# A change to a kernel

A Trainium2 kernel in Tile. Each change is traced through the code before it is run; then its result is given, and at the end why.

## The inputs

From the reference program:

~~~python
D_MODEL = 1024
BATCH = 1
SEQ = 512
DEPTH = 2
MIX_WIDTH = D_MODEL
CONV_WIDTH = MIX_WIDTH // 2
ATT_WIDTH = MIX_WIDTH - CONV_WIDTH
HEAD_DIM = 64
N_ATT_HEADS = ATT_WIDTH // HEAD_DIM
N_CONV_GROUPS = CONV_WIDTH // HEAD_DIM
CONV_K = 3
N_MEM = 256
N_XHEADS = 4
XHEAD_DIM = D_MODEL // N_XHEADS
D_FF = 2816
Q_BLOCK = 128
EPS = 1e-6
IN_COLS = 3 * CONV_WIDTH + 3 * ATT_WIDTH + N_ATT_HEADS
SPLITS = [CONV_WIDTH, 2 * CONV_WIDTH, 3 * CONV_WIDTH,
          3 * CONV_WIDTH + ATT_WIDTH, 3 * CONV_WIDTH + 2 * ATT_WIDTH,
          3 * CONV_WIDTH + 3 * ATT_WIDTH]
N_A_LAYERS = DEPTH // 2
N_B_LAYERS = DEPTH - N_A_LAYERS
QB = 128
DA_HEAD_DIM = 64
DA_HEADS = D_MODEL // (2 * DA_HEAD_DIM)
DA_QK = DA_HEADS * 2 * DA_HEAD_DIM
DA_V = DA_HEADS * 2 * DA_HEAD_DIM
DA_IN = 2 * DA_QK + DA_V + DA_V
LAMBDA_INIT = tuple(0.8 - 0.6 * math.exp(-0.3 * l) for l in range(N_A_LAYERS))
SB_HEAD_DIM = 64
SB_HEADS = D_MODEL // SB_HEAD_DIM
SB_W = SB_HEADS * SB_HEAD_DIM
def setup_inputs(seed=0):
    out = dict(first_inputs(seed))
    for name, value in second_inputs(seed + 1).items():
        if name != "x":
            out[name + "_2"] = value
    return out
def setup_inputs(seed=0):
    import zlib
    import numpy as np
    out = dict(_drawn_inputs(seed))
    spreads = {}
    factors = {'g_xattn': 4.27,
     'a_norm_2': 3.448,
     'a_q_norm_2': 8.0,
     'a_k_norm_2': 6.895,
     'a_lq1_2': 3.239,
     'a_subln_2': 5.957,
     'kv_norm_2': 7.131,
     'b_norm_2': 7.203}
    for name, (base, spread) in spreads.items():
        noise = np.random.default_rng([zlib.crc32(name.encode()), seed]).standard_normal(out[name].shape)
        drawn = base * np.exp(spread * noise) if base else spread * noise
        out[name] = __import__('jax').numpy.asarray(drawn.astype(out[name].dtype))
    for name, factor in factors.items():
        out[name] = (out[name] * factor).astype(out[name].dtype)
    return out
~~~

## The kernel

This version passes the check below.

~~~python
import numpy as np
from contextlib import ExitStack
import concourse.bass as bass
from concourse import mybir
from concourse._compat import with_exitstack
F32 = mybir.dt.float32
F32R = mybir.dt.float32r
I32 = mybir.dt.int32
AF = mybir.ActivationFunctionType
ALU = mybir.AluOpType
AX = mybir.AxisListType
PSUM = bass.MemoryType.PSUM
OVER = {}
P = 128
S = 512
D = 1024
KC = 8
NT = 4
DFF = 2816
GRP = (12, 10)
M = 256
EPS = 1e-6
NEG = -1e30
HD = 64
LAM0 = 0.2
C_MQ, C_MS, C_NTRI, C_NONE, C_TRI, C_ID2 = 0, 128, 256, 384, 512, 640
NCR = 768
C_ID, C_COS, C_SIN, C_SEL, C_NEGM, C_TOK = 0, 128, 160, 192, 200, 201
NCST = 205
def _constants():
    p = np.arange(P)[:, None]
    n = np.arange(P)[None, :]
    d = np.zeros((P, NCR), np.float32)
    d[:, C_MQ:C_MQ + P] = np.where(n > p, NEG, 0.0)
    d[:, C_MS:C_MS + P] = np.where(p >= n, NEG, 0.0)
    d[:, C_TRI:C_TRI + P] = p <= n
    d[:, C_ID2:C_ID2 + P] = p == n
    d[:, C_NTRI:C_NTRI + P] = np.where(p >= n, -1.0, 0.0)
    d[:, C_NONE:C_NONE + P] = -1.0
    c = np.zeros((P, NCST), np.float32)
    c[:, C_ID:C_ID + P] = p == n
    half = 8
    inv = np.power(np.float32(500000.0), -np.arange(half, dtype=np.float32) / half)
    ang = np.arange(S, dtype=np.float32)[:, None] * inv[None, :].astype(np.float32)
    for t in range(NT):
        c[:, C_COS + t * half:C_COS + (t + 1) * half] = np.cos(ang[t * P:(t + 1) * P])
        c[:, C_SIN + t * half:C_SIN + (t + 1) * half] = np.sin(ang[t * P:(t + 1) * P])
    for h in range(8):
        c[:, C_SEL + h] = ((np.arange(P) % 64) == h) | ((np.arange(P) % 64) == h + 8)
    c[:, C_NEGM] = -1.0 * (((np.arange(P) % 64) >= 8) & ((np.arange(P) % 64) < 16))
    for t in range(NT):
        c[:, C_TOK + t] = np.arange(P) % NT == t
    return c, d
def _cols(w):
    k, c = w.shape
    return w.reshape(k // P, P, c // P, P).transpose(2, 1, 0, 3).reshape(c // P, P, k)
def _down(w):
    out = []
    k0 = 0
    for g in GRP:
        h = g // 2
        for n in range(D // P):
            for s in range(2):
                r = w[(k0 + s * h) * P:(k0 + (s + 1) * h) * P, n * P:(n + 1) * P]
                out.append(r.reshape(h, P, P).transpose(1, 0, 2).ravel())
        k0 += g
    return np.concatenate(out)
def _rows(w):
    k, c = w.shape
    return w.reshape(4, 2, P, c // S, S).transpose(3, 0, 2, 1, 4).reshape(c // S, 4, P, 2 * S)
def _feat(x):
    t, d = x.shape
    return x.T.reshape(d // P, P, t).transpose(1, 0, 2)
def _vec(v):
    return v.reshape(-1, P).T
def _lay_out(i):
    a = {}
    a["x"] = _feat(i["x"][0])
    a["mem"] = _feat(i["mem"][0])
    for l in range(2):
        for f in ("ffn1", "ffn2"):
            a[f"{f}_gu{l}"] = _cols(i[f"w_{f}_gu"][l])
            a[f"{f}_dn{l}"] = _down(i[f"w_{f}_down"][l])
        w = i["w_mix_in"][l]
        a[f"mix_c{l}"] = _cols(w[:, :2560])
        a[f"mix_v{l}"] = _rows(w[:, 2560:3072])
        a[f"mix_o{l}"] = _cols(i["w_mix_out"][l])
        a[f"xq{l}"] = _cols(i["w_xq"][l])
        a[f"xk{l}"] = _cols(i["w_xkv"][l][:, :D])
        a[f"xv{l}"] = _rows(i["w_xkv"][l][:, D:])
        a[f"xo{l}"] = _cols(i["w_xo"][l])
    w = i["a_w_in_2"][0]
    a["da_r"] = _rows(w[:, :3 * D])
    a["da_g"] = _cols(w[:, 3 * D:])
    a["da_o"] = _rows(i["a_w_out_2"][0])
    a["sb_kv"] = _rows(i["w_kv_2"])
    a["sb_i"] = _rows(i["b_w_in_2"][0])
    a["sb_o"] = _rows(i["b_w_out_2"][0])
    cols, off = [], {}
    def put(name, v):
        off[name] = sum(c.shape[1] for c in cols)
        cols.append(v)
    def pad(v):
        z = np.zeros((P,) + v.shape[1:], np.float32)
        z[:v.shape[0]] = v
        return z
    for l in range(2):
        for n in ("g_ffn1", "g_mix", "g_xattn", "g_mem", "g_ffn2", "g_conv_out", "g_att_out"):
            put(f"{n}{l}", _vec(i[n][l]))
        for j in range(3):
            put(f"conv{l}{j}", _vec(i["w_conv"][l][j]))
        put(f"b_f{l}", pad(i["b_f"][l][:, None]))
        put(f"w_f{l}", i["w_mix_in"][l][:, 3072:].reshape(KC, P, 8).transpose(1, 0, 2).reshape(P, 64))
    put("g_final", _vec(i["g_final"]))
    put("a_norm", _vec(i["a_norm_2"][0]))
    put("kv_norm", _vec(i["kv_norm_2"]))
    put("b_norm", _vec(i["b_norm_2"][0]))
    put("subln", _vec(i["a_subln_2"][0]))
    for n in ("lq1", "lk1", "lq2", "lk2"):
        put(n, pad(i[f"a_{n}_2"][0][:, None]))
    put("q_norm", np.broadcast_to(i["a_q_norm_2"][0][None], (P, HD)))
    put("k_norm", np.broadcast_to(i["a_k_norm_2"][0][None], (P, HD)))
    a["vec"] = np.concatenate(cols, axis=1)
    a["cst"], a["cstr"] = _constants()
    return {n: np.ascontiguousarray(v) for n, v in a.items()}, off
@with_exitstack
def body(ctx: ExitStack, tc, A, off, out):
    nc = tc.nc
    pool = lambda name, bufs, **k: ctx.enter_context(tc.tile_pool(name=name, bufs=bufs, **k))
    cp = pool("cp", 1)
    sp = pool("sp", 1)
    wp = pool("wp", 4)
    mp = pool("mp", 4)
    vp = pool("vp", 2)
    pp = pool("pp", 1, space=PSUM)
    phase = ExitStack()
    ph = phase.enter_context(tc.tile_pool(name="ph", bufs=1))
    uid = [0]
    def nm(s):
        uid[0] += 1
        return f"{s}_{uid[0]}"
    BUFS = {"xs": 16, "y": 9, "tf": 3, "tb": 2, "rb": 2, "w": 4}
    PHASE = {"s": 13, "st": 8, "es": 6, "p0": 2, "pr": 4, "ta": 2, "v": 2}
    BUFS.update(OVER)
    def slot(tag="s", dt=F32R, name=None):
        if tag == "ta" and tag not in PHASE:
            tag = "tb"
        if tag in PHASE:
            return ph.tile([P, S], dt, tag=tag, name=nm(name or tag), bufs=PHASE[tag])
        return sp.tile([P, S], dt, tag=tag, name=nm(name or tag), bufs=BUFS[tag])
    def tmp(tag="tf", name=None):
        return slot(tag, F32, name)
    def bank(tag, n, name=None):
        return pp.tile([P, S], F32, tag=tag, name=nm(name or tag), bufs=n)
    TRB = OVER.get("TRB", 2)
    def mm_bank(name=None):
        return bank("mm", 4, name)
    def sc_bank(name=None):
        return bank("sc", 2, name)
    def tr_bank(name=None):
        return bank("tr", TRB, name)
    def mx_bank(name=None):
        return bank("mm", 4, name)
    def pv_bank(name=None):
        return bank("tr" if TRB == 2 else "pv", TRB, name)
    def small(n, dt=F32, c="n"):
        return mp.tile([P, n], dt, tag=f"{c}{n}", name=nm("m"), bufs=8 if n <= 8 else 6)
    V = nc.vector
    SC = nc.scalar
    TE = nc.tensor
    def f(x):
        return x.bitcast(F32)
    X = [cp.tile([P, S], F32, name=f"X{k}") for k in range(KC)]
    vec = cp.tile([P, A["vec"].shape[1]], F32, name="vec")
    cst = cp.tile([P, NCST], F32, name="cst")
    cstr = cp.tile([P, NCR], F32R, name="cstr")
    early = []
    def load_unit(src, nb):
        raw = wp.tile([P, 1024], F32, tag="raw", name=nm("raw"), bufs=3)
        nc.sync.dma_start(raw[:, :nb * P], src)
        return raw
    SC.preload_act_table_set("silu_and_others")
    nc.sync.dma_start(vec, A["vec"])
    nc.sync.dma_start(X[0], A["x"][:, 0, :])
    early.append(load_unit(A["ffn1_gu0"][0], KC))
    for k in range(1, KC):
        nc.sync.dma_start(X[k], A["x"][:, k, :])
    nc.sync.dma_start(cst, A["cst"])
    def load_cstr():
        for a in range(0, NCR, S):
            n = min(S, NCR - a)
            raw = tmp("ta")
            nc.sync.dma_start(raw[:, :n], A["cstr"][:, a:a + n])
            V.tensor_copy(cstr[:, a:a + n], raw[:, :n])
    onesr = cp.tile([P, P], F32R, name="onesr")
    V.tensor_scalar(onesr, cst[:, C_ID:C_ID + P], 0.0, 1.0, ALU.mult, ALU.add)
    ident = cst[:, C_ID:C_ID + P]
    ones = f(onesr)
    identr = cstr[:, C_ID2:C_ID2 + P]
    maskq = cstr[:, C_MQ:C_MQ + P]
    masks = cstr[:, C_MS:C_MS + P]
    ntri = cstr[:, C_NTRI:C_NTRI + P]
    nones = cstr[:, C_NONE:C_NONE + P]
    tri = cstr[:, C_TRI:C_TRI + P]
    def vc(name, k=0, n=1):
        o = off[name] + k
        return vec[:, o:o + n]
    def split(src, scale=1.0, tags=("s", "s"), name="sp"):
        hi, lo = slot(tags[0], name=name + "h"), slot(tags[1], name=name + "l")
        split_to(hi, lo, src, scale)
        return hi, lo
    def split_to(hi, lo, src, scale=1.0):
        SC.activation(hi, src, AF.Copy, scale=scale)
        if isinstance(scale, float) and scale == 1.0:
            V.tensor_tensor(lo, src, f(hi), ALU.subtract)
        else:
            V.scalar_tensor_tensor(lo, src, scale, f(hi), ALU.mult, ALU.subtract)
    def mm3(ps, l, r, start, stop):
        TE.matmul(ps, l[0], r[0], start=start, stop=False)
        TE.matmul(ps, l[0], r[1], start=False, stop=False)
        TE.matmul(ps, l[1], r[0], start=False, stop=stop)
    lo_eng = [V]
    def unit(src, nb, gain=None):
        raw = early.pop(0) if early else load_unit(src, nb)
        parts = []
        for a in range(0, nb, 4):
            n = min(4, nb - a) * P
            hi = wp.tile([P, S], F32R, tag="wh", name=nm("wh"), bufs=BUFS["w"])
            lo = wp.tile([P, S], F32R, tag="wl", name=nm("wl"), bufs=BUFS["w"])
            if gain is None:
                SC.activation(hi[:, :n], raw[:, a * P:a * P + n], AF.Copy)
                lo_eng[0].tensor_tensor(lo[:, :n], raw[:, a * P:a * P + n], f(hi[:, :n]), ALU.subtract)
            else:
                split_to(hi[:, :n], lo[:, :n], raw[:, a * P:a * P + n], gain(a // 4))
            parts.append((hi, lo))
        def block(k, n=1):
            hl = parts[k // 4]
            c = k % 4 * P
            return [t[:, c:c + n * P] for t in hl]
        return block
    def proj(src, n, xs, N=S, name=None):
        w = unit(src[n], KC)
        ps = mm_bank(name)
        for k in range(KC):
            mm3(ps[:, :N], w(k), [t[:, :N] for t in xs[k]], k == 0, k == KC - 1)
        return ps
    def group(src, xs, done, nt=NT, tok=False, gain=None, us=range(4)):
        ps = [mm_bank() if t < 3 else mx_bank() for t in range(nt)]
        for u in us:
            w = unit(src[u], KC, gain and (lambda j: gain(2 * u + j)))
            order = [(j, t) for j in range(2) for t in range(nt)]
            if u == us[-1]:
                order.sort(key=lambda o: o[1])
            for j, t in order:
                k = 2 * u + j
                a = [x[:, t * P:(t + 1) * P] for x in xs[k]] if tok else w(4 * j + t)
                b = w(4 * j, 4) if tok else xs[k]
                mm3(ps[t], a, b, k == 2 * us[0], k == 2 * us[-1] + 1)
                if u == us[-1] and j:
                    done(t, ps[t])
                yield
    def run(g):
        for _ in g:
            pass
    def proj_tok(src, xs, nt):
        ps = []
        run(group(src, xs, lambda t, p: ps.append(p), nt, True))
        return ps
    def rsqrt(hv, n):
        i = small(n, I32)
        V.tensor_scalar(i, hv.bitcast(I32), -0.5, float(0x5F3759DF - 0x400000 - 0x40000000), ALU.mult, ALU.add)
        y = i.bitcast(F32)
        for _ in range(3):
            t = small(n)
            V.tensor_tensor(t, y, y, ALU.mult)
            V.tensor_tensor(t, t, hv, ALU.mult)
            y2 = small(n)
            V.scalar_tensor_tensor(y2, t, 1.5, y, ALU.add, ALU.mult)
            y = y2
        return y
    def sumsq(chunks, w=S, scale=None):
        acc = tmp("ta", "acc")
        for k, c in enumerate(chunks):
            kw = {} if scale is None else {"scale": scale[k]}
            if k == 0:
                SC.activation(acc[:, :w], c, AF.Square, **kw)
            else:
                q = tmp("ta", "sq")
                SC.activation(q[:, :w], c, AF.Square, **kw)
                V.tensor_tensor(acc[:, :w], acc[:, :w], q[:, :w], ALU.add)
        return acc
    def tok_sum(acc, nt=NT):
        ps = tr_bank("stat")
        for t in range(nt):
            TE.matmul(ps[:, t:t + 1], acc[:, t * P:(t + 1) * P], ones[:, :1], start=True, stop=True)
        return ps
    def rstd(ps, n, inv, r=None):
        v = small(n)
        if r is None:
            V.tensor_scalar(v, ps[:, :n], -0.5 * inv, -0.5 * EPS, ALU.mult, ALU.add)
        else:
            V.tensor_tensor(v, r, r, ALU.mult)
            V.tensor_tensor(v, v, ps[:, :n], ALU.mult)
            V.tensor_scalar(v, v, -0.5 * inv, -0.5 * EPS, ALU.mult, ALU.add)
        return rsqrt(v, n)
    def bcast(r, nt=NT, rb=None):
        hl = small(8)
        rh = mp.tile([P, NT], F32R, tag="rh", name=nm("rh"), bufs=2)
        V.tensor_copy(rh, r)
        V.tensor_copy(hl[:, :NT], f(rh))
        V.tensor_tensor(hl[:, NT:], r, f(rh), ALU.subtract)
        pt = tr_bank("rt")
        TE.transpose(pt[:8, :P], hl, ident)
        dg = slot("tb", F32R, "dg")
        V.tensor_tensor(dg[:8].rearrange("p (t c) -> p t c", t=NT), pt[:8, :P].unsqueeze(1).to_broadcast([8, NT, P]),
                        cst[:8, C_TOK:C_TOK + NT].unsqueeze(2).to_broadcast([8, NT, P]), ALU.mult)
        ps = tr_bank("bc")
        TE.matmul(ps[:, :nt * P], onesr[:8], dg[:8, :nt * P], start=True, stop=True)
        rb = slot("rb", F32) if rb is None else rb
        SC.activation(rb[:, :nt * P], ps[:, :nt * P], AF.Copy)
        return rb
    def norm(gain, ahead=None):
        xs = [split(X[k], gain(k) if gain else 1.0, ("xs", "xs"), "x") for k in range(KC)]
        if ahead:
            ahead(xs)
        r = rstd(tok_sum(sumsq(X)), NT, 1.0 / D)
        return xs, r, bcast(r)
    def scaled(ps, rb, w=S, c=None, out=None):
        t = tmp("tf", "sc") if out is None else out
        if c is None:
            V.tensor_tensor(t[:, :w], ps[:, :w], rb[:, :w], ALU.mult)
        else:
            V.scalar_tensor_tensor(t[:, :w], ps[:, :w], c, rb[:, :w], ALU.mult, ALU.mult)
        return t
    last = [None]
    def table(name):
        with tc.issue_after(last[0].ins):
            ins = SC.preload_act_table_set(name)
        return tc.issue_after(ins.ins)
    def ffn(l, name):
        gu, dn = A[f"{name}_gu{l}"], A[f"{name}_dn{l}"]
        first = []
        def ahead(xs):
            for n in (0, DFF // P)[:OVER.get("AH", 1)]:
                first.append(proj(gu, n, xs))
        xs, _, rb = norm(lambda k: vc(f"g_{name}{l}", k), ahead)
        c0 = 0
        o = 0
        for g in GRP:
            acts = []
            for c in range(c0, c0 + g):
                pg = first.pop(0) if first else proj(gu, c, xs)
                pu = first.pop(0) if first else proj(gu, DFF // P + c, xs)
                z = scaled(pg, rb)
                u = scaled(pu, rb, out=slot("es", F32, "u"))
                s = tmp()
                last[0] = SC.activation(s, z, AF.Silu)
                V.tensor_tensor(s, s, u, ALU.mult)
                acts.append(split(s, tags=("s", "y" if c - c0 < 9 else "st"), name="a"))
            h = g // 2
            for n in range(KC):
                ps = mm_bank("dn")
                for half in range(2):
                    w = unit(dn[o:o + P * h * P].rearrange("(p c) -> p c", p=P), h)
                    o += P * h * P
                    for j in range(h):
                        k = half * h + j
                        mm3(ps, w(j), acts[k], k == 0, k == g - 1)
                V.scalar_tensor_tensor(X[n], ps, 0.5, X[n], ALU.mult, ALU.add)
            c0 += g
    HALF = (slice(0, 64), slice(64, 128))
    ROWS = ((1, 384), (2, 0), (1, 0), (0, 0))
    KEYS = ((0, 0), (1, 0), (2, 0), (1, 384))
    def place(tiles, at, n):
        return tiles[at[0]][:, at[1]:at[1] + n]
    def exp_rows(ps, n, e, den=None):
        nmx = small(1, c="a")
        V.tensor_reduce(nmx, ps[:, :n], AX.X, ALU.max, negate=True)
        if den is None:
            den = small(1, c="a")
        SC.activation(e, ps[:, :n], AF.Exp, bias=nmx, accum_out=den)
        return den
    def causal_pv(es, vst, ps, passes):
        first = None
        for j in range(NT):
            w = (NT - j) * P
            pt = tr_bank("tr")
            for i in range(j, NT):
                TE.transpose(pt[:, (i - j) * P:(i - j + 1) * P], es[i][:, j * P:(j + 1) * P], ident)
            hl = [slot("pr" if j else "p0") for _ in range(2)]
            hi, lo = hl[0][:, :w], hl[1][:, :w]
            split_to(hi, lo, pt[:, :w])
            if j == 0:
                first = (hi, lo)
            use = passes if j else passes[:1]
            for n, (a, b) in enumerate(use):
                TE.matmul(ps[:, j * P:], vst(a, j), (hi, lo)[b], start=j == n == 0, stop=False)
        for n, (a, b) in enumerate(passes[1:]):
            TE.matmul(ps, vst(a, 0), first[b], start=False, stop=n == len(passes) - 2)
    def head_values(vt, h):
        t = slot("v")
        v = t.rearrange("p (j two d) -> p j two d", two=2, d=HD)
        src = vt[:, :, h * HD:(h + 1) * HD]
        SC.activation(v[:, :, 0, :], src, AF.Copy)
        V.tensor_tensor(v[:, :, 1, :], src, f(v[:, :, 0, :]), ALU.subtract)
        return lambda a, j: t[:, j * P:(j + 1) * P]
    def fold(ps, y, half):
        t = tmp("tb")
        SC.activation(t[:64], ps[64:], AF.Copy)
        V.tensor_tensor(y[HALF[half]], ps[:64], t[:64], ALU.add)
    def tok_values(src, xs, r, name):
        t, g = values_group(src, xs, r, name)
        run(g)
        return t
    def values_group(src, xs, r, name, gain=None):
        t = vp.tile([P, NT, S], F32, tag="vt", name=nm(name), bufs=2)
        def done(j, ps):
            SC.activation(t[:, j, :], ps, AF.Copy, scale=r[:, j:j + 1])
        return t, group(src, xs, done, tok=True, gain=gain)
    def mix(l):
        wc = A[f"mix_c{l}"]
        xs, r, rb = norm(lambda k: vc(f"g_mix{l}", k))
        wf = vc(f"w_f{l}", 0, 64)
        wfh = mp.tile([P, 64], F32R, tag="wfh", name=nm("wfh"), bufs=1)
        wfl = mp.tile([P, 64], F32R, tag="wfl", name=nm("wfl"), bufs=1)
        split_to(wfh, wfl, wf)
        pf = mm_bank()
        for k in range(KC):
            mm3(pf[:8], (wfh[:, k * 8:(k + 1) * 8], wfl[:, k * 8:(k + 1) * 8]), xs[k], k == 0, k == KC - 1)
        z = tmp()
        V.tensor_tensor(z[:8], pf[:8], rb[:8], ALU.mult)
        V.tensor_scalar(z[:8], z[:8], vc(f"b_f{l}")[:8], None, ALU.add)
        e = tmp()
        SC.activation(e[:8], z[:8], AF.Abs)
        SC.activation(e[:8], e[:8], AF.Exp, scale=-1.0)
        SC.activation(e[:8], e[:8], AF.Ln, bias=1.0)
        V.tensor_scalar(z[:8], z[:8], -1.0, 0.0, ALU.mult, ALU.max)
        V.tensor_tensor(z[:8], z[:8], e[:8], ALU.add)
        pt = tr_bank()
        for t in range(NT):
            TE.transpose(pt[:, t * 8:(t + 1) * 8], z[:8, t * P:(t + 1) * P], ident[:8, :8])
        lf = [slot("st"), slot("st")]
        for x in lf:
            V.memset(f(x), 0.0)
        src = pt[:, :32].rearrange("p (t h) -> p t h", t=NT)
        for a in range(2):
            for b in range(2):
                o = a * 64 + b * 8
                hi, lo = (x.rearrange("p (t c) -> p t c", t=NT)[:, :, o:o + 8] for x in lf)
                split_to(hi, lo, src)
        pc = tr_bank()
        seq = ((0, 0), (1, 0), (1, 1), (2, 0), (2, 1), (3, 0), (3, 1), (0, 1))
        trio = slot("st")
        V.tensor_copy(trio, ones[:, :1].to_broadcast([P, S]))
        V.tensor_copy(trio[:, :P], f(tri))
        for t, b in seq:
            TE.matmul(pc[:, t * P:], lf[b][:, t * P:(t + 1) * P], trio[:, :S - t * P],
                      start=t == b == 0, stop=t == 0 and b == 1)
        ch = slot("st")
        SC.activation(ch, pc, AF.Copy)
        crow = slot("v")
        V.scalar_tensor_tensor(crow, f(ch), cst[:, C_NEGM:C_NEGM + 1], pc, ALU.mult, ALU.add)
        vt = tok_values(A[f"mix_v{l}"][0], xs, r, "mv")
        def att(h, q, k):
            hf = h % 2
            own, oth = HALF[hf], HALF[1 - hf]
            q1, q2, k1, k2 = (slot("st", name=n) for n in ("q1", "q2", "k1", "k2"))
            SC.activation(q1[own], q[own], AF.Copy)
            SC.activation(q2[own], q[own], AF.Copy)
            V.tensor_tensor(q2[oth], q[own], f(q1[own]), ALU.subtract)
            V.tensor_scalar(q1[oth], ones[oth, :1].to_broadcast([64, S]),
                            cst[oth, C_SEL + h:C_SEL + h + 1], None, ALU.mult)
            SC.activation(k1[own], k[own], AF.Copy)
            SC.activation(k2[oth], k[own], AF.Copy)
            V.tensor_tensor(k2[own], k[own], f(k1[own]), ALU.subtract)
            V.tensor_copy(k1[oth], f(crow[oth]))
            et = [slot("es", F32) for _ in range(3)]
            es = []
            for i in range(NT):
                n = (i + 1) * P
                ps = sc_bank("sco")
                qs = slice(i * P, n)
                TE.matmul(ps[:, :n], q1[:, qs], k1[:, :n], start=True, stop=False)
                TE.matmul(ps[:, i * P:n], identr, maskq, start=False, stop=False)
                TE.matmul(ps[:, :n], q2[:, qs], k2[:, :n], start=False, stop=True)
                e = place(et, ROWS[i], n)
                rd = small(1, c="a")
                V.reciprocal(rd, exp_rows(ps, n, e))
                V.tensor_scalar(e, e, rd, None, ALU.mult)
                es.append(e)
            return es
        def att_out(h, es, y):
            vst = head_values(vt, h)
            ps = pv_bank()
            causal_pv(es, vst, ps, ((0, 0), (0, 1)))
            fold(ps, y, h % 2)
        def conv(c):
            zc = scaled(proj(wc, 4 + c, xs), rb2, out=slot("y", F32))
            V.tensor_tensor(zc, zc, proj(wc, 8 + c, xs), ALU.mult)
            cv = tmp()
            w0, w1, w2 = (vc(f"conv{l}{j}", c) for j in range(3))
            SC.activation(cv, zc, AF.Copy, scale=w2)
            V.scalar_tensor_tensor(cv[:, 1:], zc[:, :S - 1], w1, cv[:, 1:], ALU.mult, ALU.add)
            V.scalar_tensor_tensor(cv[:, 2:], zc[:, :S - 2], w0, cv[:, 2:], ALU.mult, ALU.add)
            V.tensor_tensor(zc, cv, proj(wc, c, xs), ALU.mult)
            return zc
        rb2 = slot("rb", F32)
        V.tensor_tensor(rb2, rb, rb, ALU.mult)
        yatt, ycv, ya = [], [], []
        def qk(c):
            return scaled(proj(wc, 12 + c, xs), rb, c=0.125), scaled(proj(wc, 16 + c, xs), rb)
        pair = qk(0)
        es = att(0, *pair)
        for h in range(8):
            c = h // 2
            if h % 2 == 0:
                y = slot("y", F32)
            elif c < 3:
                pair = qk(c + 1)
            nxt = att(h + 1, *pair) if h < 7 else None
            att_out(h, es, y)
            es = nxt
            if h % 2:
                yatt.append(y)
                ya.append(split(y, vc(f"g_att_out{l}", c), ("xs", "xs"), "ya"))
                ycv.append(conv(c))
        rc = rstd(tok_sum(sumsq(ycv)), NT, 1.0 / 512, r)
        V.tensor_tensor(rc, rc, r, ALU.mult)
        bc = bcast(rc)
        kv = mem_kv(l)
        yc = []
        for c, y in enumerate(ycv):
            V.scalar_tensor_tensor(y, y, vc(f"g_conv_out{l}", c), bc, ALU.mult, ALU.mult)
            yc.append(split(y, tags=("xs", "xs"), name="yc"))
        ba = bcast(rstd(tok_sum(sumsq(yatt)), NT, 1.0 / 512))
        for n in range(KC):
            w = unit(A[f"mix_o{l}"][n], KC)
            pc = mm_bank("oc")
            for k in range(4):
                mm3(pc, w(k), yc[k], k == 0, k == 3)
            V.tensor_tensor(X[n], X[n], pc, ALU.add)
            pa = mm_bank("oa")
            for k in range(4):
                mm3(pa, w(4 + k), ya[k], k == 0, k == 3)
            t = scaled(pa, ba)
            V.tensor_tensor(X[n], X[n], t, ALU.add)
        return kv
    def load_mem(b):
        raw = tmp("tf", "mem")
        nc.sync.dma_start(raw.rearrange("p (k t) -> p k t", k=2), A["mem"][:, 2 * b:2 * b + 2, :])
        return raw
    def mem_stats():
        acc = None
        for b in range(4):
            raw = load_mem(b)
            if acc is None:
                acc = tmp("ta")
                SC.activation(acc, raw, AF.Square)
            else:
                q = tmp("ta")
                SC.activation(q, raw, AF.Square)
                V.tensor_tensor(acc, acc, q, ALU.add)
        V.tensor_tensor(acc[:, :M], acc[:, :M], acc[:, M:], ALU.add)
        r = rstd(tok_sum(acc, 2), 2, 1.0 / D)
        rm = cp.tile([P, NT], F32, name="rm")
        V.memset(rm, 0.0)
        V.tensor_copy(rm[:, :2], r)
        rbm = cp.tile([P, M], F32, name="rbm")
        bcast(rm, 2, rbm)
        return rm, rbm
    mem_r = []
    def mem_kv(l):
        rm, rbm = mem_r
        ms = []
        for b in range(4):
            raw = load_mem(b)
            hi, lo = slot(), slot("st")
            for j in range(2):
                sl = slice(j * M, (j + 1) * M)
                split_to(hi[:, sl], lo[:, sl], raw[:, sl], vc(f"g_mem{l}", 2 * b + j))
                ms.append((hi[:, sl], lo[:, sl]))
        ks = []
        hi = lo = None
        for n in range(KC):
            t = scaled(proj(A[f"xk{l}"], n, ms, M), rbm, M)
            if n % 2 == 0:
                hi, lo = slot(), slot()
            sl = slice((n % 2) * M, (n % 2 + 1) * M)
            split_to(hi[:, sl], lo[:, sl], t[:, :M])
            ks.append((hi[:, sl], lo[:, sl]))
        vh, vl = (vp.tile([P, 4 * S], F32R, tag="vt", name=nm("xv"), bufs=2) for _ in range(2))
        vs = []
        for b in range(2):
            pv = proj_tok(A[f"xv{l}"][b], ms, 2)
            vs.append([])
            for t in range(2):
                c = slice((2 * b + t) * S, (2 * b + t + 1) * S)
                split_to(vh[:, c], vl[:, c], pv[t], rm[:, t:t + 1])
                vs[b].append((vh[:, c], vl[:, c]))
        return ks, vs
    def xattn(l, kv):
        ks, vs = kv
        xs, _, rb = norm(lambda k: vc(f"g_xattn{l}", k))
        def scores(h):
            qs = [split(scaled(proj(A[f"xq{l}"], 2 * h + d, xs), rb, c=0.0625), tags=("st", "st"), name="xq")
                  for d in range(2)]
            et = [slot("es", F32) for _ in range(2)]
            es = []
            for i in range(NT):
                ps = sc_bank("sco")
                for d in range(2):
                    mm3(ps[:, :M], [t[:, i * P:(i + 1) * P] for t in qs[d]], ks[2 * h + d], d == 0, d == 1)
                e = et[i // 2][:, i % 2 * M:(i % 2 + 1) * M]
                rd = small(1, c="a")
                V.reciprocal(rd, exp_rows(ps, M, e))
                V.tensor_scalar(e, e, rd, None, ALU.mult)
                es.append(e)
            return es
        def apply(h, es):
            pr = []
            for j in range(2):
                ps = tr_bank("tr")
                for i in range(NT):
                    TE.transpose(ps[:, i * P:(i + 1) * P], es[i][:, j * P:(j + 1) * P], ident)
                pr.append(split(ps, tags=("pr", "pr")))
            o = []
            for d in range(2):
                ps = pv_bank()
                c = (2 * h + d) % 4 * P
                for j in range(2):
                    mm3(ps, [t[:, c:c + P] for t in vs[h // 2][j]], pr[j], j == 0, j == 1)
                o.append(split(ps, tags=("y", "s"), name="o"))
            return o
        o = []
        es = scores(0)
        for h in range(1, 5):
            nxt = scores(h) if h < 4 else None
            o += apply(h - 1, es)
            es = nxt
        for n in range(KC):
            ps = proj(A[f"xo{l}"], n, o)
            V.tensor_tensor(X[n], X[n], ps, ALU.add)
    for l in range(2):
        ffn(l, "ffn1")
        if l == 0:
            load_cstr()
            mem_r.extend(mem_stats())
        with table("natural_log_exp_and_others"):
            kv = mix(l)
            xattn(l, kv)
        ffn(l, "ffn2")
    gp = cp.tile([P, KC], F32, name="gp")
    V.tensor_tensor(gp, vc("g_final", 0, KC), vc("a_norm", 0, KC), ALU.mult)
    xs = [split(X[k], gp[:, k:k + 1], ("xs", "xs"), "x") for k in range(KC)]
    ps1 = tok_sum(sumsq(X))
    ps2 = tok_sum(sumsq(X, scale=[vc("g_final", k) for k in range(KC)]))
    r1 = rstd(ps1, NT, 1.0 / D)
    r2 = rstd(ps2, NT, 1.0 / D, r1)
    r = cp.tile([P, NT], F32, name="rfin")
    V.tensor_tensor(r, r1, r2, ALU.mult)
    rb1 = bcast(r1)
    rb = bcast(r)
    for k in range(KC):
        V.scalar_tensor_tensor(X[k], X[k], vc("g_final", k), rb1, ALU.mult, ALU.mult)
    def da_consts():
        pl = small(2)
        V.tensor_tensor(pl[:, 0:1], vc("lq1"), vc("lk1"), ALU.mult)
        V.tensor_tensor(pl[:, 1:2], vc("lq2"), vc("lk2"), ALU.mult)
        psl = tr_bank()
        TE.matmul(psl[:, :2], ones, pl, start=True, stop=True)
        el = small(2)
        SC.activation(el, psl[:, :2], AF.Exp)
        nlam = cp.tile([P, 1], F32, name="nlam")
        V.tensor_tensor(nlam, el[:, 1:2], el[:, 0:1], ALU.subtract)
        V.tensor_scalar(nlam, nlam, -LAM0, None, ALU.add)
        gsub = cp.tile([P, 1], F32, name="gsub")
        V.tensor_scalar(gsub, vc("subln"), 0.5 * (1.0 - LAM0), None, ALU.mult)
        return nlam, gsub
    def da_qk(b, gain, tag="s"):
        ps = proj_tok(A["da_r"][b], xs, NT)
        ts = []
        ss = small(32)
        for t in range(NT):
            x = slot(tag, F32, "qk")
            SC.activation(x, ps[t], AF.Copy, scale=r[:, t:t + 1])
            q = tmp("ta")
            SC.activation(q, x, AF.Square)
            V.tensor_reduce(ss[:, t * 8:(t + 1) * 8], q.rearrange("p (m d) -> p m d", d=HD), AX.X, ALU.add)
            ts.append(x)
        V.tensor_scalar(ss, ss, -0.5 / HD, -0.5 * EPS, ALU.mult, ALU.add)
        rr = rsqrt(ss, 32)
        g = vc(gain, 0, HD)
        for t in range(NT):
            x = ts[t].rearrange("p (m d) -> p m d", d=HD)
            V.tensor_tensor(x, x, rr[:, t * 8:(t + 1) * 8].unsqueeze(2).to_broadcast([P, 8, HD]), ALU.mult)
            V.tensor_tensor(x, x, g.unsqueeze(1).to_broadcast([P, 8, HD]), ALU.mult)
            rot = x[:, :, 0:16].rearrange("p m (two d) -> p m two d", two=2)
            pcs = tmp()
            pc, psn = pcs[:, :P], pcs[:, P:2 * P]
            pcv = pc.rearrange("p (m two d) -> p m two d", two=2, d=8)
            psv = psn.rearrange("p (m two d) -> p m two d", two=2, d=8)
            co = cst[:, C_COS + t * 8:C_COS + t * 8 + 8].unsqueeze(1).to_broadcast([P, 16, 8])
            si = cst[:, C_SIN + t * 8:C_SIN + t * 8 + 8].unsqueeze(1).to_broadcast([P, 16, 8])
            co = co.rearrange("p (m two) d -> p m two d", two=2)
            si = si.rearrange("p (m two) d -> p m two d", two=2)
            V.tensor_tensor(pcv, rot, co, ALU.mult)
            V.tensor_tensor(psv, rot, si, ALU.mult)
            V.tensor_tensor(rot[:, :, 0, :], pcv[:, :, 0, :], psv[:, :, 1, :], ALU.subtract)
            V.tensor_tensor(rot[:, :, 1, :], pcv[:, :, 1, :], psv[:, :, 0, :], ALU.add)
        return ts
    def da_head(hl, q, k):
        def feat(ts):
            ps = sc_bank("ft")
            for t in range(NT):
                TE.transpose(ps[:, t * P:(t + 1) * P], ts[t][:, hl * P:(hl + 1) * P], ident)
            return ps
        pq = feat(q)
        qst = []
        for m in range(2):
            own, oth = HALF[m], HALF[1 - m]
            s = slot("st", name="dq")
            SC.activation(s[own], pq[own], AF.Copy, scale=0.125)
            V.scalar_tensor_tensor(s[oth], pq[own], 0.125, f(s[own]), ALU.mult, ALU.subtract)
            qst.append(s)
        pk = feat(k)
        kl = slot("st", name="dkl")
        kst = []
        for m in range(2):
            own, oth = HALF[m], HALF[1 - m]
            s = slot("st", name="dk")
            SC.activation(s[own], pk[own], AF.Copy)
            SC.activation(s[oth], pk[own], AF.Copy)
            V.tensor_tensor(kl[own], pk[own], f(s[own]), ALU.subtract)
            kst.append(s)
        et = [slot("es", F32) for _ in range(3)]
        es = []
        d1 = small(4, c="a")
        for i in range(NT):
            n = (i + 1) * P
            qs = slice(i * P, n)
            e12 = []
            for m in range(2):
                ps = sc_bank("sco")
                TE.matmul(ps[:, :n], qst[m][:, qs], kst[m][:, :n], start=True, stop=False)
                TE.matmul(ps[:, i * P:n], identr, maskq, start=False, stop=False)
                TE.matmul(ps[:, :n], qst[m][HALF[m], qs], kl[HALF[m], :n], start=False, stop=True)
                e = tmp("ta", "e2")[:, :n] if m else place(et, ROWS[i], n)
                d2 = exp_rows(ps, n, e, None if m else d1[:, i:i + 1])
                e12.append(e)
            c = small(1, c="a")
            V.reciprocal(c, d2)
            V.scalar_tensor_tensor(c, c, d1[:, i:i + 1], nlam, ALU.mult, ALU.mult)
            V.scalar_tensor_tensor(e12[0], e12[1], c, e12[0], ALU.mult, ALU.add)
            es.append(e12[0])
        r1 = small(4, c="a")
        V.reciprocal(r1, d1)
        return es, r1
    def da_out(hl, es, r1, vt, y):
        vh, vl = slot("v"), slot("v")
        src = vt[:, :, hl * P:(hl + 1) * P]
        split_to(vh.rearrange("p (j d) -> p j d", d=P), vl.rearrange("p (j d) -> p j d", d=P), src)
        vhl = (vh, vl)
        ps = pv_bank()
        causal_pv(es, lambda a, j: vhl[a][:, j * P:(j + 1) * P], ps, ((0, 0), (0, 1), (1, 0)))
        o = tmp("tb", "o")
        SC.activation(o, ps, AF.Copy)
        q2 = tmp("tb", "o2")
        SC.activation(q2, o, AF.Square)
        pst = tok_sum(q2)
        rr = rstd(pst, NT, 1.0 / P, r1)
        V.tensor_tensor(rr, rr, r1, ALU.mult)
        V.scalar_tensor_tensor(y, o, gsub, bcast(rr), ALU.mult, ALU.mult)
    def da_gate(h):
        z = scaled(proj(A["da_g"], h, xs), rb)
        g = slot("s", F32, "gate")
        last[0] = SC.activation(g, z, AF.Tanh, scale=0.5)
        V.scalar_tensor_tensor(g, g, 1.0, z, ALU.add, ALU.mult)
        return g
    def out_proj(src, yo):
        ys = [split(y, tags=("xs", "xs"), name="yn") for y in yo]
        for b in range(2):
            run(group(src[b], ys, lambda t, ps: add_x(4 * b + t, ps)))
    def add_x(n, ps):
        V.tensor_tensor(X[n], X[n], ps, ALU.add)
    with table("exp_and_others"):
        nlam, gsub = da_consts()
        yo = []
        def vals(b):
            return tok_values(A["da_r"][4 + b], xs, r, "dv")
        q = [da_qk(0, "q_norm"), None]
        k = [da_qk(2, "k_norm"), None]
        vt = [vals(0), None]
        st = da_head(0, q[0], k[0])
        for h in range(8):
            b = h // 4
            with tc.high_priority(300):
                nxt = da_head((h + 1) % 4, q[(h + 1) // 4], k[(h + 1) // 4]) if h < 7 else None
                y = slot("s" if b else "y", F32, "yd")
                da_out(h % 4, *st, vt[b], y)
            yo.append(y)
            st = nxt
            if h == 0:
                q[1] = da_qk(1, "q_norm")
            elif h == 1:
                k[1] = da_qk(3, "k_norm", "y")
            elif h == 2:
                vt[1] = vals(1)
            elif h > 3:
                for a in (2 * h - 8, 2 * h - 7):
                    V.tensor_tensor(yo[a], yo[a], da_gate(a), ALU.mult)
        out_proj(A["da_o"], yo)
    phase.close()
    ph = ctx.enter_context(tc.tile_pool(name="ph2", bufs=1))
    PHASE = {"st": OVER.get("st2", 6), "v": 2, "kq": 4}
    xs, r, rb = norm(None)
    g_kv = lambda k: vc("kv_norm", k)
    g_b = lambda k: vc("b_norm", k)
    kq = [slot("y", F32, "kq") for _ in range(9)] + [slot("kq", F32) for _ in range(4)] + [slot("rb", F32, "kq")]
    kf = kq[:4] + kq[:2] + kq[4:6]
    yq = kq[6:]
    sg = [kq[2], kq[3], kq[0], kq[1]]
    WB = OVER.get("WB", (3, 1, 2, 2, 1, 1))
    def wide(tag, dt, n):
        return ph.tile([P, 1280], dt, tag=tag, name=nm(tag), bufs=n)
    OFF = (0, 512, 1024, 896)
    def key(t, j):
        return t[:, OFF[j]:OFF[j] + (NT - j) * P]
    def sb_head(h, q):
        hf = h % 2
        own, oth = HALF[hf], HALF[1 - hf]
        k = kf[h // 2]
        qs, ks, kl = (slot("st", name=n) for n in ("bq", "bk", "bkl"))
        SC.activation(qs[own], q[own], AF.Copy)
        V.tensor_tensor(qs[oth], q[own], f(qs[own]), ALU.subtract)
        SC.activation(ks[own], k[own], AF.Copy)
        SC.activation(ks[oth], k[own], AF.Copy)
        V.tensor_tensor(kl[own], k[own], f(ks[own]), ALU.subtract)
        z = wide("z", F32, WB[0])
        e = wide("e", F32, WB[1])
        for j in range(NT):
            w = (NT - j) * P
            js = slice(j * P, (j + 1) * P)
            ps = sc_bank("z")
            TE.matmul(ps[:, :w], ks[:, js], qs[:, j * P:], start=True, stop=False)
            TE.matmul(ps[:, :P], identr, masks, start=False, stop=False)
            TE.matmul(ps[:, :w], kl[own, js], qs[own, j * P:], start=False, stop=True)
            SC.activation(key(z, j), ps[:, :w], AF.Copy)
        V.tensor_scalar(e.bitcast(I32), z.bitcast(I32), 0x7FFFFFFF, None, ALU.bitwise_and)
        SC.activation(e, e, AF.Exp, scale=-1.0)
        SC.activation(e, e, AF.Ln, bias=1.0)
        V.scalar_tensor_tensor(e, z, 0.0, e, ALU.max, ALU.add)
        sps = wide("sph", F32R, WB[2]), wide("spl", F32R, WB[3])
        split_to(*sps, e)
        return z, sps
    def sb_out(h, z, sps, y):
        for j in range(NT):
            w = (NT - j) * P
            su = tr_bank("su")
            parts = [(j, 0)] + [(jj, b) for jj in range(j + 1, NT) for b in range(2)] + [(j, 1)]
            for jj, b in parts:
                TE.matmul(su[:, (jj - j) * P:w], ntri if jj == j else nones, key(sps[b], jj),
                          start=jj == j and b == 0, stop=jj == j and b == 1)
            V.tensor_tensor(key(z, j), key(z, j), su[:, :w], ALU.add)
        SC.activation(z, z, AF.Exp)
        ahl = wide("ah", F32R, WB[4]), wide("al", F32R, WB[5])
        split_to(*ahl, z)
        vst = head_values(vt[h // 8], h % 8)
        po = pv_bank()
        for j, b in ((0, 0), (1, 0), (1, 1), (2, 0), (2, 1), (3, 0), (3, 1), (0, 1)):
            TE.matmul(po[:, j * P:], vst(0, j), key(ahl[b], j), start=j == b == 0, stop=j == 0 and b == 1)
        fold(po, y, h % 2)
    def sb_gate(c, ps):
        z = scaled(ps, rb)
        g = tmp("ta", "sg")
        V.tensor_scalar(g, z, -80.0, None, ALU.max)
        SC.activation(g, g, AF.Exp, scale=-1.0)
        SC.activation(g, g, AF.Ln, bias=1.0)
        SC.activation(g, g, AF.Exp, scale=-1.0)
        if c < 4:
            V.tensor_tensor(g, g, z, ALU.mult)
            V.tensor_tensor(yq[c], yq[c], g, ALU.mult)
        else:
            V.tensor_tensor(sg[c - 4], g, z, ALU.mult)
            sb_finish(c)
    parts = [0] * KC
    def sb_finish(c):
        parts[c] += 1
        if parts[c] == 2:
            V.tensor_tensor(yq[c], yq[c], sg[c - 4], ALU.mult)
    def store(n, ps):
        o = tmp("tf", "out")
        V.tensor_tensor(o, X[n], ps, ALU.add)
        nc.sync.dma_start(out[:, n, :], o)
    ys = []
    def halves(hf):
        for c in range(4 * hf, 4 * hf + 4):
            if len(ys) == c:
                ys.append(split(yq[c], tags=("xs", "xs"), name="yn"))
        for b in range(2):
            done = store if hf else add_x
            yield from group(A["sb_o"][b], ys, lambda t, ps: done(4 * b + t, ps), us=range(2 * hf, 2 * hf + 2))
    def keys_group(b):
        return group(A["sb_kv"][b], xs, lambda t, ps: scaled(ps, rb, out=kf[4 * b + t]), gain=g_kv)
    def queries_group(b):
        return group(A["sb_i"][b], xs, lambda t, ps: scaled(ps, rb, c=0.125, out=yq[4 * b + t]), gain=g_b)
    def gates_group(b):
        return group(A["sb_i"][2 + b], xs, lambda t, ps: sb_gate(4 * b + t, ps), gain=g_b)
    with table("natural_log_exp_and_others"):
        run(keys_group(0))
        run(queries_group(0))
        st = [sb_head(0, yq[0])]
        vt = [None, None]
        vt[0], g = values_group(A["sb_kv"][2], xs, r, "sv", g_kv)
        run(g)
        def later():
            yield from keys_group(1)
            yield from queries_group(1)
            vt[1], g = values_group(A["sb_kv"][3], xs, r, "sv", g_kv)
            yield from g
            for b in range(2):
                yield from gates_group(b)
            yield from halves(0)
        fill, steps = later(), 0
        for h in range(16):
            with tc.high_priority(OVER.get("PA", 100)):
                if h < 15:
                    st.append(sb_head(h + 1, yq[(h + 1) // 2]))
                sb_out(h, *st.pop(0), yq[h // 2])
            if h % 2 and h > 8:
                sb_finish(h // 2)
            while steps < 192 * (h + 1) // 15:
                next(fill, None)
                steps += 1
        run(halves(1))
def build(shapes, off):
    import concourse.bacc as _bacc
    import concourse.tile as _tile
    nc = _bacc.Bacc("TRN2", target_bir_lowering=False, num_devices=1)
    A = {n: nc.dram_tensor(f"in_{n}", s, F32, kind="ExternalInput").ap() for n, s in shapes.items()}
    out = nc.dram_tensor("out_0", (P, KC, S), F32, kind="ExternalOutput").ap()
    with _tile.TileContext(nc) as tc:
        body(tc, A, off, out)
    return nc
def kernel(**inputs):
    from concourse.bass_utils import run_bass_kernel_spmd as _run
    arrays, off = _lay_out({n: np.asarray(v) for n, v in inputs.items()})
    nc = build({n: v.shape for n, v in arrays.items()}, off)
    r = _run(nc, [{f"in_{n}": v for n, v in arrays.items()}], core_ids=[0])
    got = r.results[0]["out_0"]
    return np.ascontiguousarray(got.transpose(2, 1, 0).reshape(1, S, D))
~~~

## The check

Each version is built for the chip and then run in the instruction-level simulator with its race detector on. The run must end, and the outputs must be finite and agree with the reference within bounds. A version can fail by a data race, a semaphore race, a deadlock, NaN or inf, wrong values, a read of memory that it has not written, or a refusal by the build. The simulator fills memory that was never written with NaN and refuses most reads of bytes that still belong to an earlier tile. Tile gives a tile its slot at its first write; tiles of one tag take their slots in the order in which the code first writes them, while other ready work may be reordered; a deadlock over slots is found when the kernel is built.

## Change 1, to the kernel above

~~~diff
--- before.py
+++ after.py
@@ -140,7 +140,7 @@
         uid[0] += 1
         return f"{s}_{uid[0]}"
     BUFS = {"xs": 16, "y": 9, "tf": 3, "tb": 2, "rb": 2, "w": 4}
-    PHASE = {"s": 13, "st": 8, "es": 6, "p0": 2, "pr": 4, "ta": 2, "v": 2}
+    PHASE = {"s": 11, "g": 2, "st": 8, "es": 6, "p0": 2, "pr": 4, "ta": 2, "v": 2}
     BUFS.update(OVER)
     def slot(tag="s", dt=F32R, name=None):
         if tag == "ta" and tag not in PHASE:
@@ -772,7 +772,7 @@
         V.scalar_tensor_tensor(y, o, gsub, bcast(rr), ALU.mult, ALU.mult)
     def da_gate(h):
         z = scaled(proj(A["da_g"], h, xs), rb)
-        g = slot("s", F32, "gate")
+        g = slot("g", F32, "gate")
         last[0] = SC.activation(g, z, AF.Tanh, scale=0.5)
         V.scalar_tensor_tensor(g, g, 1.0, z, ALU.add, ALU.mult)
         return g
~~~

### Trace

1. The diff, in order.
 - Hunk 1, `PHASE`: tag `s` falls from 13 slots to 11, and a new tag `g` gets 2. Both live in the SBUF pool `ph`, with [128, 512] tiles of 4-byte elements, 2 KiB per partition each.
 - Hunk 2, `da_gate`: the tile `g` takes tag `g` instead of `s`. Shape, dtype and the later accesses stay.
 No PSUM tag, index or hand-written semaphore is touched.

2. Space and naming. 13 slots become 11 + 2, so `ph` keeps its size. `slot("g", F32, "gate")` finds `g` in `PHASE` and takes `ph.tile(..., bufs=2)`. The only caller of `da_gate` is the differential-attention phase, before `phase.close()` and before the second `PHASE`, which has no `g`. No lookup fails.

3. The gate tile itself. `last[0] = SC.activation(g, z, AF.Tanh, scale=0.5)` writes all 512 columns, `V.scalar_tensor_tensor(g, g, 1.0, z, ...)` rewrites them, and `V.tensor_tensor(yo[a], yo[a], da_gate(a), ALU.mult)` reads them. Each gate ends at that multiply. Gates 0 and 1 fill the two slots, and gate 2 takes the slot of gate 0 after its multiply. The engines and memory of these accesses are as before. This place closes.

4. Who else holds `s`, now with 11? The users are: `slot()` by default in `mem_kv`, `split(s, tags=("s", ...))` in `ffn`, `tags=("y", "s")` in `xattn`, `da_qk`, and `yd` for b = 1. The first one to run is `ffn(0, "ffn1")`.

5. `ffn`, group 0, with `GRP = (12, 10)`. The loop `for c in range(c0, c0 + g)` makes 12 trips. Each ends with `acts.append(split(s, tags=("s", "y" if c - c0 < 9 else "st"), name="a"))`, so each trip takes one `s` tile for the high part. The local `s` is `tmp()`, tag `tf`, and takes none.
 - c = 0: `s` slot 1 of 11, low part in `y` slot 1 of 9.
 - c = 5: `s` slot 6, `y` slot 6.
 - c = 10: `s` slot 11, the last one, low part in `st`.
 - c = 11: a twelfth `s` tile, first written by `SC.activation(hi, src, AF.Copy, scale=scale)`.
 The low parts fit: 9 in `y` and 3 of 8 in `st`.

6. Can one of the first 11 high tiles be released before that twelfth write? Their readers are `mm3(ps, w(j), acts[k], k == 0, k == g - 1)`, under `for n in range(KC)`, so `acts[0]` is read for n = 0 and again for every n up to 7. A release of `acts[0]` depends on all its accessors, the n = 7 matmul included. The same holds for `acts[1]` to `acts[10]`.

7. Could the scheduler run the k = 0 matmuls for all n early, without k = 11? Each n has its own `ps = mm_bank("dn")`, tag `mm` with 4 banks. The bank of n = 0 is free only after `V.scalar_tensor_tensor(X[n], ps, 0.5, X[n], ...)`, which reads the sum after the k = 11 matmul. Banks for n = 0 to 3 can be open together at most; n = 4 needs the bank of an earlier n, which needs `acts[11]`. So the n = 7 read of `acts[0]` cannot precede the write of `acts[11]`, in any order.

8. The cycle: write of `acts[11]` high waits for an `s` slot; the slot waits for the n = 7 matmul; that waits for an `mm` bank; the bank waits for the n = 0 sum; the sum waits for `acts[11]`. With 13 slots the twelfth tile had its own slot and one was spare. No other `s` tile is live here to be released instead.

9. Remaining places, briefly. `mem_kv` takes 4 `s` tiles in `ms` and 8 in `ks`, 12 in all, but the `ms` readers in the `xv` projections do not need the last `ks` tile, so that alone need not close a cycle. `da_qk` blocks 0, 2 and 1 take 12; q[0] ends with `da_head(3, ...)`, which needs no block-1 tile, so again a delay is conceivable rather than a cycle. Both come after the first feed-forward block.

10. Weighing. The shortage in `ffn` is met in the first group of the first layer and holds on every schedule. No stale read or wrong value arises ahead of it, since the twelfth tile gets no slot at all. The forecast is a slot deadlock, expected to be found while the kernel is built.

Verdict before the run: it deadlocks (chance of passing: 2 in 100).

### Result

The version deadlocked.

~~~text
DeadlockException: Deadlock detected!
Tile ah_242_1160 (needed by I-1162, InstActivation from kernel.py::213) is waiting for a slot of tag 's' of pool 'ph' (bufs=11); all of that tag's slots are held by ah_106_512, ah_123_593, ah_140_674, ah_157_755, ah_174_836, ah_191_917, ah_208_998, ah_225_1079, ah_55_269, ah_72_350, ah_89_431.
Tile wh_290_1399 (needed by I-1401, InstActivation from kernel.py::231) is waiting for a slot of tag 'wh' of pool 'wp' (bufs=4); all of that tag's slots are held by wh_253_1199, wh_264_1257, wh_275_1315, wh_286_1373.
Tile raw_305_1483 (needed by I-1484, InstDMACopy from kernel.py::180) is waiting for a slot of tag 'raw' of pool 'wp' (bufs=3); all of that tag's slots are held by raw_289_1397, raw_294_1425, raw_300_1455.
If the tiles on a line above must be live at the same time, raise bufs= for their tag or give some of them another tag.
  line 947, in kernel: nc = build({n: v.shape for n, v in arrays.items()}, off)
  line 941, in build: with _tile.TileContext(nc) as tc:
~~~

## Trying a fix

Steps 5 to 8 found this fault: ah_242_1160 is the twelfth high tile, and the eleven ah tiles from ah_55_269 to ah_225_1079 are acts[0] to acts[10]. Tag s needs 12 slots; g can supply the missing one, because gates are consumed one at a time.

~~~diff
--- before.py
+++ after.py
@@ -141,5 +141,5 @@
         return f"{s}_{uid[0]}"
     BUFS = {"xs": 16, "y": 9, "tf": 3, "tb": 2, "rb": 2, "w": 4}
-    PHASE = {"s": 11, "g": 2, "st": 8, "es": 6, "p0": 2, "pr": 4, "ta": 2, "v": 2}
+    PHASE = {"s": 12, "g": 1, "st": 8, "es": 6, "p0": 2, "pr": 4, "ta": 2, "v": 2}
     BUFS.update(OVER)
     def slot(tag="s", dt=F32R, name=None):
~~~

Twelve s slots hold every acts high tile, and also the other peaks in code order: 4 + 8 in mem_kv, and 12 for da_qk blocks 0, 2 and 1. The pool still totals 13 such slots, so space is unchanged. With one g slot, each gate waits for the previous multiply into yo[a], which needs no later gate. The remaining risk is an uncounted live s tile, and it looks small. Chance of passing: 95 in 100.

The patched version passed the check.

The run confirms that 12 `s` slots and one `g` slot pass the check; it was not made on a chip. The patch cures the fault and keeps the gates in their own tag. It gives up one of the two gate slots, so each gate's first write waits for the previous gate's multiply into `yo[a]`. Keeping `"g": 2` beside `"s": 12` would take 2 KiB more per partition, which no run tried.

## Why change 1 failed

A tile waits for its slot until an earlier tile of its tag is released; the message states the wait, and the count of 12 comes from the code. Before the change, `"s": 13` gave the twelfth high part its own slot. The `wh` and `raw` lines name weight tiles of tags that the change does not touch. They are likely a consequence: weights staged ahead whose consumers stand behind the missing tile.

On a chip. The build stops while the instructions are being ordered, so no program exists and nothing reaches a chip.

The trace in hindsight. Steps 5 to 8 decided it and hold. The message bears them out: all the holders are `ah_` tiles, and an `ah_` tile waits.

Step 9 left `mem_kv` and `da_qk` as doubts. The build stopped on the `ffn` tile, so the result with 11 slots settles neither. On `da_qk` the step is too mild: it reads only the direct data and misses the order within tag `ta`. With 11 slots the last block-1 tile `x` waits for a tile of `q[0]` or `k[0]`, and its square `q = tmp("ta")` waits with it. The `tmp("ta", "e2")` tiles of `da_head(2, ...)` are first written after that square, and the `sc` banks that `da_head(3, ...)` needs for its transposes free only after the exponentials that write those tiles. By the code and the order rule of the check this closes a cycle, not only a delay, though it was not run.

The patched version has 12 `s` slots, enough for either peak of 12. Step 3, on two gate slots, was not settled: the first build stopped elsewhere, and the patched version has one.

To carry over. When slots are moved from a shared tag to a new one, count the tiles of the old tag that every user keeps live at once, not only the user being moved; here an earlier phase needed 12 and was left 11.
